# A change to a kernel

A Trainium2 kernel in raw Bass. Each change is traced through the code before it is run; then its result is given, and at the end why.

## The inputs

From the reference program:

~~~python
D_MODEL = 1024
BATCH = 1
SEQ = 512
DEPTH = 2
N_META = 16
N_EVEN = (DEPTH + 1) // 2
N_ODD = DEPTH // 2
S5_WIDTH = D_MODEL // 2
S5_GROUP = 16
S5_GROUPS = S5_WIDTH // S5_GROUP
S5_STATE = 64
S5_DT_MIN = 0.001
S5_DT_MAX = 0.1
SB_HEAD_DIM = 64
SB_WIDTH = D_MODEL // 2
SB_HEADS = SB_WIDTH // SB_HEAD_DIM
SB_BLOCK = 128
HG_WIDTH = D_MODEL
HG_DK = 128
HG_HEADS = HG_WIDTH // HG_DK
HG_DV = HG_WIDTH // HG_HEADS
HG_CHUNK = 64
D_FF = 4 * D_MODEL
IN_AB = S5_WIDTH + 3 * SB_WIDTH
IN_C = 4 * HG_WIDTH
ALPHA = (2.0 * DEPTH) ** 0.25
BETA = (8.0 * DEPTH) ** -0.25
LN_EPS = 1e-5
RMS_EPS = 1e-6
kernel_name = 'hybrid_s5_stickbreak_hgrn2_deepnorm_meta'
~~~

The reference program's inputs, by name, type and shape:

~~~text
x: float32 [1, 512, 1024]
meta: float32 [16, 1024]
w_in_ab: float32 [1, 1024, 2048]
s5_lam_re: float32 [1, 32, 64]
s5_lam_im: float32 [1, 32, 64]
s5_log_dt: float32 [1, 32]
s5_b_re: float32 [1, 32, 64, 16]
s5_b_im: float32 [1, 32, 64, 16]
s5_c_re: float32 [1, 32, 16, 64]
s5_c_im: float32 [1, 32, 16, 64]
s5_d: float32 [1, 32, 16]
s5_w_glu: float32 [1, 512, 512]
s5_b_glu: float32 [1, 512]
w_out_ab: float32 [1, 1024, 1024]
w_in_c: float32 [1, 1024, 4096]
hgrn_gamma: float32 [2, 1024]
hgrn_norm_g: float32 [1, 1024]
w_out_c: float32 [1, 1024, 1024]
ln_mix_g: float32 [2, 1024]
ln_mix_b: float32 [2, 1024]
mlp_w_up: float32 [2, 1024, 4096]
mlp_b_up: float32 [2, 4096]
mlp_w_down: float32 [2, 4096, 1024]
mlp_b_down: float32 [2, 1024]
ln_mlp_g: float32 [2, 1024]
ln_mlp_b: float32 [2, 1024]
~~~

## The kernel

This version passes the check below. Parts that the changes do not touch are left out, as marked.

~~~python
from contextlib import ExitStack
import concourse.bass as bass
from concourse import mybir
ALU = mybir.AluOpType
ACT = mybir.ActivationFunctionType
F32 = mybir.dt.float32
F32R = mybir.dt.float32r
I32 = mybir.dt.int32
P = 128
D = 1024
KC = D // P
SEQ, NMETA = 512, 16
L = SEQ + NMETA
LH = L // 2
LPAD = 640
LEAD = 112
# ... lines 17 to 20 left out
CH = 4
NCH = L // CH
NBLK = 5
NPAIR = 4
# ... lines 25 to 30 left out
STAGES = {}
# ... lines 32 to 34 left out
    for name, slots, tiles in [
        ("uqk", 6, 12), ("v", 2, 2 * NBLK), ("glu", 1, 4), ("out_ab", 4, 8),
        ("up00", 8, 16), ("down00", 8, 8), ("up01", 8, 16), ("down01", 8, 8),
        *layer1, ("g", 4, 8), ("out_c", 4, 8),
        ("up10", 8, 16), ("down10", 8, 8), ("up11", 8, 16), ("down11", 8, 8),
    ]:
# ... lines 41 to 52 left out
    for name, (_, _, _, tiles) in STAGES.items():
# ... lines 54 to 59 left out
FREE = 1
NROWS = 13
BIG = 1.0e30
UNIT_A = 432
UNIT = (UNIT_A, 400, 512)
NUNIT = 6 * NPAIR
class Chain:
    def __init__(self, eng, sem):
        self.eng, self.sem, self.count = eng, sem, 0
    def step(self, ins):
        ins.then_inc(self.sem, 1)
        self.count += 1
    def settle(self):
        self.eng.wait_ge(self.sem, self.count)
def trunk(nc, x, meta, w_in_ab, s5_lam_re, s5_lam_im, s5_log_dt, s5_b_re, s5_b_im, s5_c_re, s5_c_im,
          s5_d, s5_w_glu, s5_b_glu, w_out_ab, w_in_c, hgrn_gamma, hgrn_norm_g, w_out_c,
          ln_mix_g, ln_mix_b, mlp_w_up, mlp_b_up, mlp_w_down, mlp_b_down, ln_mlp_g, ln_mlp_b, out):
    with ExitStack() as ctx:
        def sb(name, shape, dt=F32, where=ctx):
            return where.enter_context(nc.sbuf_tensor(name, shape, dt))
        def sem(name):
# ... lines 81 to 90 stand in the diff
        hh = sb("hh", [P, KC, LEAD + L], F32R)[:, :, LEAD:]
        hl = sb("hl", [P, KC, LEAD + L], F32R)[:, :, LEAD:]
# ... lines 93 to 97 left out
        tmp = sb("tmp", [P, 2, L])
        tmq = sb("tmq", [P, 2, L])
        total = sb("total", [P, L])
        ident = sb("ident", [P, P])
# ... lines 102 to 104 left out
        cols_b = sb("cols_b", [P, 112])
        lbp = sb("lbp", [P, 8, 8])
        m0 = ExitStack()
# ... lines 108 to 122 stand in the diff
        m0x = ExitStack()
        x_tok = sb("x_tok", [P, 4, D], F32, m0x)
        meta_tok = sb("meta_tok", [NMETA, D], F32, m0x)
        m0x.close()
        er = sb("er", [P, 16, NCH], F32, m0a)
        ei = sb("ei", [P, 16, NCH], F32, m0a)
# ... lines 129 to 131 left out
        ntri = sb("ntri", [P, P], F32, m0b)
        nones = sb("nones", [P, P], F32, m0b)
        hide = sb("hide", [P, UNIT_A], F32, m0b)
        hide0 = sb("hide0", [P, 4 * NMETA], F32, m0b)
        ident_r = sb("ident_r", [P, P], F32R, m0b)
        hide_r = sb("hide_r", [P, UNIT_A], F32R, m0b)
        hide0_r = sb("hide0_r", [P, 4 * NMETA], F32R, m0b)
        al = sb("al", [P, 2, 512], F32, m0b)
        sp = sb("sp", [P, 6, 512], F32, m0b)
        sp0 = sb("sp0", [P, 2, 4 * NMETA], F32, m0b)
        w0 = sb("w0", [P, 2, 4 * NMETA], F32, m0b)
# ... lines 143 to 148 left out
        def carve(src, at, shape):
            n = 1
            for k in shape:
                n *= k
# ... lines 153 to 160 stand in the diff
        m1k = ExitStack()
        kd = sb("kd", [P, 8, LEAD + L], F32, m1k)[:, :, LEAD:]
# ... lines 163 to 166 left out
        on = kd
# ... lines 168 to 175 left out
        same = sb("same", [P, P], F32, m1)
# ... lines 177 to 187 left out
        pb = ctx.enter_context(nc.psum_tensor("pb", [P, 8, 512], F32))
# ... lines 189 to 193 left out
        def halves(ap):
            return ap.rearrange("p (a c) -> p a c", a=2)
# ... lines 196 to 212 left out
        att_consts = sem("att_consts")
# ... lines 214 to 219 left out
        mix_hi = sem("mix_hi")
        mix_ready = sem("mix_ready")
# ... lines 222 to 239 left out
        par_dve = sem("par_dve")
        par_act = sem("par_act")
# ... lines 242 to 250 stand in the diff
        added = sem("added")
        rotated = sem("rotated")
        kern_done = sem("kern_done")
        kt_copied = sem("kt_copied")
        ss_ready = sem("ss_ready")
        y_done = sem("y_done")
        s5_y = sem("s5_y")
        ge_in = sem("ge_in")
        ge_gate = sem("ge_gate")
        ge_step = sem("ge_step")
        y_ready = sem("y_ready")
        gate_ready = sem("gate_ready")
        glu_out = sem("glu_out")
        z0_ready = sem("z0_ready")
        l0_ready = sem("l0_ready")
        sp0_ready = sem("sp0_ready")
        acc0_ready = sem("acc0_ready")
        w0_ready = sem("w0_ready")
        pv0_done = sem("pv0_done")
        mask_r = sem("mask_r")
# ... lines 271 to 277 left out
        o_hi = sem("o_hi")
# ... lines 279 to 303 left out
        def emptied(name, t):
            by, n = EMPTIED[STAGES[name][2] + t]
            return emptied_by[by], n
        def free_bank(name, t):
            by, n = EMPTIED[STAGES[name][2] + t - 2]
            return emptied_by[by], n
        def out_bank(t, half):
# ... lines 311 to 344 stand in the diff
                for name, (s0, slots, t0, tiles) in STAGES.items():
                    if s0 <= c < s0 + slots:
                        sp_.wait_ge(tile_done, t0 + tiles * (c - s0 + 1) // slots)
# ... lines 348 to 396 left out
        def _(pool):
# ... lines 398 to 406 left out
            def lows_ln(n):
# ... lines 408 to 424 left out
                if n < 3:
                    for m in range(KC):
                        pool.wait_ge(ln_out, 8 * n + m + 1)
                        pool.wait_ge(ln_hi, 8 * n + m + 1)
                        pool.tensor_tensor(flat(name, hl[:, m, :]), flat(name, h[:, m, :]),
                                           flat(name, hh[:, m, :].bitcast(F32)), ALU.subtract).then_inc(ready, 1)
            pool.memset(ident[:, :], 0.0).then_inc(consts, 1)
            pool.wait_ge(consts, 1)
            pool.affine_select(out=ident[:, :], in_=ident[:, :], compare_op=ALU.not_equal, fill=1.0,
# ... lines 434 to 436 left out
            low(0)
            low(1)
# ... lines 439 to 454 stand in the diff
            pool.memset(hide0[:, :], 0.0).then_inc(att_consts, 1)
            pool.wait_ge(att_consts, 4)
            pool.affine_select(out=ntri[:, :], in_=ntri[:, :], compare_op=ALU.is_ge, fill=0.0,
                               base=0, pattern=[[-1, P]], channel_multiplier=1).then_inc(att_consts, 1)
            for c0 in (16, 160):
                pool.affine_select(out=hide[:, c0:c0 + P], in_=hide[:, c0:c0 + P], compare_op=ALU.is_gt, fill=-BIG,
                                   base=0, pattern=[[1, P]], channel_multiplier=-1).then_inc(att_consts, 1)
            hide0_v = hide0[:, :].rearrange("p (a b) -> p a b", a=4)
            pool.affine_select(out=hide0_v, in_=hide0_v, compare_op=ALU.is_gt, fill=-BIG,
                               base=0, pattern=[[0, 4], [1, NMETA]], channel_multiplier=-1).then_inc(att_consts, 1)
            pool.affine_select(out=hide[:, 0:16], in_=hide[:, 0:16], compare_op=ALU.is_gt, fill=-BIG,
                               base=P - NMETA, pattern=[[1, NMETA]], channel_multiplier=-1).then_inc(att_consts, 1)
            pool.wait_ge(att_consts, 9)
            pool.affine_select(out=hide[:, 0:16], in_=hide[:, 0:16], compare_op=ALU.is_ge, fill=-BIG,
                               base=NMETA - P, pattern=[[0, NMETA]], channel_multiplier=1).then_inc(att_consts, 1)
            for i in range(NPAIR):
                y = uqk[:, i, :]
                pool.wait_ge(s5_y, 4 + FREE)
                pool.tensor_tensor(ga[:, :], y, y, ALU.mult).then_inc(ge_step, 1)
                pool.wait_ge(ge_step, i * 5 + 1)
                pool.tensor_scalar(ga[:, :], ga[:, :], 0.044715, 1.0, ALU.mult, ALU.add).then_inc(ge_step, 1)
                pool.wait_ge(ge_step, i * 5 + 2)
                pool.tensor_tensor(ga[:, :], ga[:, :], y, ALU.mult).then_inc(ge_step, 1)
                pool.wait_ge(ge_step, i * 5 + 3)
                pool.tensor_scalar(ga[:, :], ga[:, :], -GATE_MAX / 1.5957691216057308, None, ALU.max).then_inc(ge_in, 1)
# ... lines 480 to 488 stand in the diff
                lows(name)
# ... lines 490 to 496 left out
            def out_low(i):
                pool.wait_ge(mix_hi, 4 + i + 1)
# ... lines 499 to 511 left out
        def _(pe):
# ... lines 513 to 525 left out
            def run(name, rh, rl, ready_=None, order=None, cols_=256, kcs=KC, first=0, between=None):
                s0, slots, t0, tiles = STAGES[name]
# ... lines 528 to 543 left out
            def run_after(name, n):
                s0, _, t0, _ = STAGES[name]
# ... lines 546 to 561 left out
            def run_tok(name, starts, pieces=None):
                s0, slots, t0, _ = STAGES[name]
# ... lines 564 to 626 left out
            pe.transpose(pb[:, 5, 0:112], lin_b[:, :], ident[0:112, 0:112]).then_inc(rows_t, 1)
# ... lines 628 to 630 left out
            for ri in range(2):
                for q in range(4):
                    mm = pe.transpose(pb[:, 6 + ri, q * P:(q + 1) * P], cn[:, ri, q].rearrange("p d c -> p (d c)"),
                                      ident[:, :])
# ... lines 635 to 722 stand in the diff
                         [(0, 200, 128, 128), (200, 400, 128, 328)],
                         [(0, 256, 0, NMETA), (256, 512, 0, NMETA + 256)]][s]
                for first, (c0, c1, k0, q0) in enumerate(parts):
                    for hd, ps in enumerate(halves_of):
                        pe.matmul(pb[:, 2 * s + hd, c0:c1], uqk[ps, i + 8, k0:k0 + P], uqk[ps, i + 4, q0:q0 + c1 - c0],
                                  start=first == 0, stop=False, skip_group_check=True)
                c, mask = [(288, hide_r[:, 0:288]), (P, hide_r[:, 16:144]), (P - NMETA, hide_r[:, 32:144])][s]
                for hd in range(2):
                    pe.matmul(pb[:, 2 * s + hd, 0:c], ident_r[:, :], mask, start=False, stop=False,
                              skip_group_check=True).then_inc(z_ready, 1)
            def acc(g):
                i, n, s, hd, ps = head(g)
# ... lines 735 to 743 left out
                elif s == 1:
                    later(128, 256, sa[:, 160:288], False)
                    pe.wait_ge(later_ready, 4 * i + hd + 1)
                    mm = later(256, 400, lb[:, hd, :], True)
                else:
                    later(112, 240, sb_[:, 0:P], False)
                    pe.wait_ge(later_ready, 4 * i + hd + 3)
                    mm = later(240, 512, lc[:, hd, :], True)
                mm.then_inc(acc_ready, 1)
# ... lines 753 to 780 stand in the diff
            pv_pair(NUNIT // 2 - 1)
            run("glu", hh, hl, lambda n: (y_ready, n + 1), cols_=512, kcs=4)
            run("out_ab", hh, hl, lambda n: (o_evac, n + 2) if n < 4 else (mix_ready, n - 3),
# ... lines 784 to 787 left out
            def keys(i):
                pe.wait_ge(f_ke, 2 * i + 2)
                pe.wait_ge(*emptied(f"q{i // 2}", i % 2))
# ... lines 791 to 804 left out
            def chunk_sums(i):
                vc = slice(i * P, (i + 1) * P)
# ... lines 807 to 815 left out
            def head_output(i):
                vc = slice(i * P, (i + 1) * P)
# ... lines 818 to 895 left out
        def _(act):
# ... lines 897 to 903 left out
            def run(name, empty):
                s0, slots, t0, tiles = STAGES[name]
# ... lines 906 to 933 left out
            act.activation(pt[:, 0, :], cols_b[:, 96:112], ACT.Exp).then_inc(par_act, 1)
            act.wait_ge(par_dve, 2)
            act.activation(pt[:, 3, :], pt[:, 1, :], ACT.Exp).then_inc(par_act, 1)
            act.activation(lbp[:, 3, :], lbp[:, 1, :], ACT.Exp).then_inc(par_act, 1)
            act.activation(lbp[:, 4, :], lbp[:, 2, :], ACT.Exp).then_inc(par_act, 1)
            act.wait_ge(par_dve, 3)
            act.activation(pt[:, 6, :], pt[:, 5, :], ACT.Sin).then_inc(par_act, 1)
# ... lines 941 to 946 stand in the diff
                    j, k = divmod(t, NBLK)
                    n = rows(k)
# ... lines 949 to 989 stand in the diff
                me.step(act.activation(a, a, ACT.Exp, scale=-1.0))
                me.settle()
                return act.activation(a, a, ACT.Ln, bias=1.0)
            def pre(g):
# ... lines 994 to 998 left out
                softplus_part(al[:, g % 2, 0:c], pb[:, n, 0:c]).then_inc(l_ready, 1)
            def weigh(g):
# ... lines 1001 to 1004 left out
                    act.wait_ge(pv_done, g - 2 - g % 2)
# ... lines 1006 to 1012 stand in the diff
                me.settle()
# ... lines 1014 to 1032 stand in the diff
                if n == 4:
                    gelu_gate(i)
            weigh(NUNIT - 2)
            weigh(NUNIT - 1)
            outputs(NPAIR - 1)
# ... lines 1038 to 1045 left out
            s0, _, t0, per = STAGES["glu"]
            for m in range(per):
                e = tmp[:, (t0 + m) % 2, :]
                act.wait_ge(*emptied("glu", m))
                me.step(act.activation(e, e, ACT.Exp, scale=-1.0))
                me.settle()
                me.step(act.activation(e, e, ACT.Ln, bias=1.0))
                me.settle()
                act.activation(e, e, ACT.Exp, scale=-1.0).then_inc(gate_ready, 1)
# ... lines 1055 to 1061 stand in the diff
                me.settle()
                act.activation(o, o, ACT.Exp, scale=-0.5).then_inc(guessed, 1)
            def run_ln(n, bias=None):
                name = LN_STAGE[n]
                s0, slots, t0, tiles = STAGES[name]
# ... lines 1067 to 1096 left out
            def mlp(layer):
                for half in range(2):
                    c0 = 64 + 32 * layer + 16 * half
# ... lines 1100 to 1104 left out
            def f_gate(n):
# ... lines 1106 to 1113 left out
                act.activation(lf[:, :], e, ACT.Ln, bias=lbp[:, 5, n:n + 1],
                               scale=lbp[:, 6, n:n + 1]).then_inc(f_ln, 1)
# ... lines 1116 to 1202 left out
        def _(dve):
            me = Chain(dve, dve_self)
            TT, TS, STT = dve.tensor_tensor, dve.tensor_scalar, dve.scalar_tensor_tensor
# ... lines 1206 to 1230 left out
            def step(ins):
                me.step(ins)
                me.settle()
# ... lines 1234 to 1307 left out
            def powers_times(o, k1, srcr, srci, neg, done):
                t = carve(scratch, 0, [16, k1, 16])
                pr, pi = (pw[:, k, :, 0:k1].unsqueeze(3).broadcast_to([P, 16, k1, 16]) for k in range(2))
                xr, xi = (v.unsqueeze(2).broadcast_to([P, 16, k1, 16]) for v in (srcr, srci))
                step(TT(o[:, 0], pr, xr, ALU.mult))
                step(TT(t, pi, xi, ALU.mult))
                step(TT(o[:, 0], o[:, 0], t, ALU.subtract))
                step(TT(o[:, 1], pr, xi, ALU.mult))
                step(TT(t, pi, xr, ALU.mult))
                if neg:
                    line1 = o[:, 1].rearrange("p a b c -> p (a b c)")
                    STT(line1, line1, -1.0, t.rearrange("p a b c -> p (a b c)"), ALU.mult, ALU.subtract).then_inc(done, 1)
                else:
                    TT(o[:, 1], o[:, 1], t, ALU.add).then_inc(done, 1)
                dve.wait_ge(done, 1)
            for g, ps in enumerate(halves_of):
# ... lines 1324 to 1330 stand in the diff
            n = 1
            while n < NCH:
                m = min(n, NCH - n)
                wr, wi = (ew[:, k, :].unsqueeze(2).broadcast_to([P, 16, m]) for k in (0, 1))
# ... lines 1335 to 1342 left out
                if n < NCH:
# ... lines 1344 to 1346 left out
                    me.step(TT(ew[:, 0, :], ew[:, 2, :], ew[:, 3, :], ALU.subtract))
                    step(TS(ew[:, 1, :], ew[:, 4, :], 2.0, None, ALU.mult))
            dve.wait_ge(c_turned, 1)
            for ri in range(2):
                for g, ps in enumerate(halves_of):
# ... lines 1352 to 1392 stand in the diff
                    dve.wait_ge(y_done, q - 1)
                me.step(TT(va, eq, vb, ALU.mult))
                step(TT(vc, fq, vd, ALU.mult))
                step(TT(sr, va, vc, ALU.subtract))
                me.step(TT(va, eq, vd, ALU.mult))
                step(TT(vc, fq, vb, ALU.mult))
                TT(si, va, vc, ALU.add).then_inc(ss_ready, 1)
# ... lines 1400 to 1406 stand in the diff
                dve.wait_ge(l_ready, g + 1)
                if g >= 6:
                    dve.wait_ge(acc_ready, g - 3)
                STT(sp[:, n, 0:c], pb[:, n, 0:c], 0.0, al[:, g % 2, 0:c], ALU.max, ALU.add).then_inc(sp_ready, 1)
            def later_a(g, hd):
# ... lines 1412 to 1416 left out
            def later_b(g, i, hd):
                a, b, o = sp[:, hd, :], sp[:, 2 + hd, :], lc[:, hd, :]
                dve.wait_ge(sp_ready, g + 1)
                dve.wait_ge(later_ready, 4 * i + hd + 1)
                me.step(TT(o[:, 0:P], b[:, P:256], a[:, 160:288], ALU.add))
# ... lines 1422 to 1431 stand in the diff
                soft(g)
                if s == 0:
# ... lines 1434 to 1442 stand in the diff
            outputs_low(NPAIR - 1)
            t0 = STAGES["glu"][2]
            for m in range(5):
                if m < 4:
                    dve.wait_ge(tile_done, t0 + m + 1)
                    TS(halves(tmp[:, (t0 + m) % 2, :]), dense("glu", m), cols_b[:, 48 + m:49 + m], -GATE_MAX,
                       ALU.add, ALU.max).then_inc(emptied_by["dve"], 1)
# ... lines 1450 to 1461 stand in the diff
                    hm = flat(name, h[:, t, :])
                    wait_tile(name, t)
                    STT(hm, hm, ALPHA, flat(name, tmp[:, (t0 + t) % 2, :]), ALU.mult, ALU.add).then_inc(tmp_free, 1)
            def inv_sqrt(guess, x_, t, o, n):
# ... lines 1466 to 1469 left out
            def layer_norm(n, scale, bias=None):
                name = LN_STAGE[n]
                t0 = STAGES[name][2]
# ... lines 1473 to 1498 left out
                for t in range(4, KC - 1):
# ... lines 1500 to 1503 left out
                    ins = TT(tot, tot, hm(t), ALU.add)
# ... lines 1505 to 1528 left out
            def hidden(name):
                t0 = STAGES[name][2]
# ... lines 1531 to 1679 left out
~~~

## The check

Each version is built for the chip and then run in the instruction-level simulator with its race detector on. The run must end, and the outputs must be finite and agree with the reference within bounds. A version can fail by a data race, a semaphore race, a deadlock, NaN or inf, wrong values, a read of memory that it has not written, or a refusal by the build. The simulator fills memory that was never written with NaN and refuses most reads of bytes that still belong to an earlier tile.

## Change 1, to the kernel above

~~~diff
--- before.py
+++ after.py
@@ -81,10 +81,9 @@
             return ctx.enter_context(nc.semaphore(name))
         h = sb("h", [P, KC, L])
         mi = ExitStack()
-        btt = sb("btt", [P, 2, 4, P], F32, mi)
-        kt = sb("kt", [P, 2, 4, CH, 32], F32, mi)
-        bt = sb("bt", [P, 2, 4, CH, 32], F32, mi)
-        b0r = sb("b0r", [P, 2, 4, CH, 32], F32, mi)
+        btt = sb("btt", [P, 2, CH, P], F32, mi)
+        kt = sb("kt", [P, 2, CH, 32], F32, mi)
+        bt = sb("bt", [P, 2, 2, CH, 4, 32], F32, mi)
         cm = sb("cm", [P, 2, 2, 4, 5, 32], F32, mi)
         ss = sb("ss", [P, 2, 2, 4, NCH + 1], F32, mi)
         mi.close()
@@ -108,15 +107,15 @@
         uqk = sb("uqk", [P, 12, L], F32, m0)
         v0 = sb("v0", [P, NBLK, 512], F32, m0)
         m0a = ExitStack()
-        pw = sb("pw", [P, 2, 16, 5], F32, m0a)
-        bb = sb("bb", [P, 2, 16, 16], F32, m0a)
         cn = sb("cn", [P, 2, 4, 2, 64], F32, m0a)
-        co = sb("co", [P, 2, 16, 16], F32, m0a)
         lin_a = sb("lin_a", [P, P], F32, m0a)
         lin_b = sb("lin_b", [112, P], F32, m0a)
+        bb = sb("bb", [P, 2, 16, 16], F32, m0a)
+        co = sb("co", [P, 2, 16, 16], F32, m0a)
+        pw = sb("pw", [P, 2, 16, 5], F32, m0a)
         ldt = sb("ldt", [112, 2], F32, m0a)
         pt = sb("pt", [P, 26, 16], F32, m0a)
-        wb = sb("wb", [P, 2, 16, CH, 16], F32, m0a)
+        wb = sb("wb", [P, 2, CH, 16, 16], F32, m0a)
         wc = sb("wc", [P, 2, 16, 5, 16], F32, m0a)
         group = sb("group", [P, 2], F32, m0a)
         ew = sb("ew", [P, 5, 16], F32, m0a)
@@ -153,8 +152,6 @@
             names = [f"a{k}" for k in range(len(shape))]
             return src[:, at:at + n].rearrange(f"p ({' '.join(names)}) -> p {' '.join(names)}", **dict(zip(names, shape)))
         ga, ge = tmq[:, 0, :], tmq[:, 1, :]
-        uj = [w.rearrange("p (a c) -> p a c", a=4)
-              for w in (tmp[:, 0, :], tmp[:, 1, :], total[:, :])]
         rt = [tmq[:, par, :].rearrange("p (a c) -> p a c", a=4) for par in range(2)]
         m1 = ExitStack()
         v1 = sb("v1", [P, NBLK, D], F32, m1)
@@ -242,9 +239,8 @@
         c_turned = sem("c_turned")
         wb_ready = sem("wb_ready")
         wc_ready = sem("wc_ready")
-        zeroed = sem("zeroed")
         bt_ready = sem("bt_ready")
-        uj_ready = sem("uj_ready")
+        decays_ready = sem("decays_ready")
         cm_ready = sem("cm_ready")
         bt_turned = sem("bt_turned")
         btt_copied = sem("btt_copied")
@@ -311,34 +307,16 @@
             return (4, 5, 7, 6)[t] if half else t
         block = ctx.enter_context(nc.Block())
         halves_of = [slice(0, 64), slice(64, 128)]
-        def decays(eng, q):
-            eng.memset(rt[q % 2][:, :, 0:1], 0.0)
-            return eng.tensor_copy(rt[q % 2][:, :, 1:NCH],
-                                    pt[:, 18, 4 * q:4 * q + 4].unsqueeze(2).broadcast_to([P, 4, NCH - 1]))
-        def blocks(eng, o, x_, n):
-            return eng.tensor_tensor(o.rearrange("p a k (g c) -> p (a k) g c", g=2),
-                                      x_.rearrange("p a k c -> p (a k) c").unsqueeze(2).broadcast_to([P, n, 2, 16]),
-                                      group[:, :].unsqueeze(1).unsqueeze(3).broadcast_to([P, n, 2, 16]), ALU.mult)
-        def b_blocks(eng, q):
-            for ri in range(2):
-                ins = blocks(eng, bt[:, ri], wb[:, ri, 4 * q:4 * q + 4], 4 * CH)
-            ins.then_inc(bt_ready, 1)
-            eng.wait_ge(bt_ready, q + 1)
-            for ri in range(2):
-                ins = eng.tensor_copy(b0r[:, ri], bt[:, ri, :, 0:1, :].broadcast_to([P, 4, CH, 32]))
-            return ins
-        def c_blocks(eng, q):
-            for ri in range(2):
-                ins = blocks(eng, cm[:, q % 2, ri], wc[:, ri, 4 * q:4 * q + 4], 4 * 5)
-            return ins
+        def in_chunks(v):
+            return v.rearrange("p (c j) -> p c j", j=CH)
+        def by_token(v):
+            return v.rearrange("p (j c) -> p c j", j=CH)
         def squares(m):
             return sqs[:, :] if m == 0 else tmq[:, m % 2, :]
         def gain_shift(n, m):
             layer, which = divmod(n, 2)
             g, b = 32 * which + 8 * layer + m, 32 * which + 16 + 8 * layer + m
             return cols_a[:, g:g + 1], cols_a[:, b:b + 1]
-        def y_bank(q):
-            return 4 if q == 3 else 6
         @block.sync
         def _(sp_):
             def free(c):
@@ -439,16 +417,7 @@
             lows("uqk")
             lows("v")
             pool.wait_ge(wb_ready, 1)
-            pool.wait_ge(wc_ready, 1)
-            for q in range(1, 4):
-                pool.wait_ge(bt_turned, q)
-                pool.wait_ge(kern_done, q)
-                b_blocks(pool, q)
-                if q >= 2:
-                    pool.wait_ge(y_done, q - 1)
-                    pool.wait_ge(ss_ready, q - 1)
-                decays(pool, q)
-                c_blocks(pool, q).then_inc(cm_ready, 1)
+            pool.wait_ge(c_turned, 1)
             pool.memset(ntri[:, :], -1.0).then_inc(att_consts, 1)
             pool.memset(nones[:, :], -1.0).then_inc(att_consts, 1)
             pool.memset(hide[:, :], 0.0).then_inc(att_consts, 1)
@@ -480,9 +449,10 @@
                 pool.wait_ge(ge_gate, i + 1)
                 pool.tensor_tensor(y, y, ge[:, :], ALU.mult).then_inc(ge_step, 1)
                 pool.wait_ge(ge_step, i * 5 + 4)
-                pool.tensor_copy(hh[:, i, :], y).then_inc(ge_step, 1)
+                pool.tensor_copy(in_chunks(hh[:, i, :]), by_token(y)).then_inc(ge_step, 1)
                 pool.wait_ge(ge_step, i * 5 + 5)
-                pool.tensor_tensor(hl[:, i, :], y, hh[:, i, :].bitcast(F32), ALU.subtract).then_inc(y_ready, 1)
+                pool.tensor_tensor(in_chunks(hl[:, i, :]), by_token(y), in_chunks(hh[:, i, :].bitcast(F32)),
+                                   ALU.subtract).then_inc(y_ready, 1)
             lows("glu")
             lows_ln(0)
             for name in ["up00", "down00", "up01"]:
@@ -635,88 +605,99 @@
             mm.then_inc(c_turned, 1)
             run_tok("v", [(min(b * P, L - P), P) for b in range(NBLK)])
             pe.wait_ge(*emptied("v", 9))
+            rows_of = [slice(32 * p, 32 * p + 32) for p in range(4)]
             def turn_b(q):
                 pe.wait_ge(bt_ready, q + 1)
+                if q >= 2:
+                    pe.wait_ge(kt_copied, q - 1)
+                for ri in range(2):
+                    for k in range(CH):
+                        mm = pe.transpose(pb[:, 4 + ri, k * P:(k + 1) * P], bt[:, q % 2, ri, k].rearrange("p a c -> p (a c)"), ident[:, :])
+                mm.then_inc(bt_turned, 1)
+            def inputs(q):
+                pe.wait_ge(btt_copied, q + 1)
                 if q:
-                    pe.wait_ge(kt_copied, q)
+                    pe.wait_ge(rotated, q)
                 for ri in range(2):
-                    for p in range(4):
-                        mm = pe.transpose(pb[:, 4 + ri, p * P:(p + 1) * P],
-                                          bt[:, ri, p].rearrange("p a b -> p (a b)"), ident[:, :])
-                mm.then_inc(bt_turned, 1)
+                    for k in range(CH):
+                        j = CH - 1 - k
+                        for p, ps in enumerate(rows_of):
+                            mm = pe.matmul(pb[:, p, ri * NCH:(ri + 1) * NCH], btt[ps, ri, k, :],
+                                           uqk[ps, q, j * NCH:(j + 1) * NCH], start=ri == 0 and k == 0,
+                                           stop=ri == 1 and k == CH - 1, skip_group_check=True)
+                mm.then_inc(added, 1)
+            def kernels(q):
+                pe.wait_ge(cm_ready, q + 1)
+                if q < 3:
+                    pe.wait_ge(btt_copied, q + 2)
+                for ri in range(2):
+                    for p, ps in enumerate(rows_of):
+                        mm = pe.matmul(pb[ps, 4, 0:P], bt[:, q % 2, ri, 0, p, :],
+                                       cm[:, q % 2, ri, p, 0:CH].rearrange("p a b -> p (a b)"),
+                                       start=ri == 0, stop=ri == 1, skip_group_check=True)
+                mm.then_inc(kern_done, 1)
             def outputs(q):
+                def y(t, p):
+                    return pb[rows_of[p], 6 + t // 2, (t % 2) * NCH:(t % 2 + 1) * NCH]
+                pe.wait_ge(kt_copied, q + 1)
+                if q:
+                    pe.wait_ge(s5_y, q + FREE)
+                for t in range(CH):
+                    for j in range(t + 1):
+                        for p, ps in enumerate(rows_of):
+                            pe.matmul(y(t, p), kt[ps, q % 2, t - j, :], uqk[ps, q, j * NCH:(j + 1) * NCH],
+                                      start=t % 2 == 0 and j == 0, stop=False, skip_group_check=True)
                 pe.wait_ge(ss_ready, q + 1)
-                pe.wait_ge(kt_copied, q + 1)
-                if 0 < q < 3:
-                    pe.wait_ge(s5_y, q + FREE)
-                for p in range(4):
-                    o = pb[:, y_bank(q) + p // 2, (p % 2) * NCH:(p % 2 + 1) * NCH]
-                    pe.matmul(o, kt[:, q % 2, p].rearrange("p a b -> p (a b)"), uj[q % 3][:, p, :],
-                              start=p % 2 == 0, stop=False, skip_group_check=True)
+                for t in range(CH):
                     for ri in range(2):
-                        mm = pe.matmul(o, cm[:, q % 2, ri, p, 1:5].rearrange("p a b -> p (a b)"),
-                                       ss[:, q % 2, ri, p, 0:NCH],
-                                       start=False, stop=(p % 2 == 1 and ri == 1), skip_group_check=True)
+                        for p in range(4):
+                            mm = pe.matmul(y(t, p), cm[:, q % 2, ri, p, 1 + t, :], ss[:, q % 2, ri, p, 0:NCH],
+                                           start=False, stop=t % 2 == 1 and ri == 1, skip_group_check=True)
                 mm.then_inc(y_done, 1)
             turn_b(0)
             for q in range(4):
-                pe.wait_ge(btt_copied, q + 1)
-                pe.wait_ge(uj_ready, q + 1)
-                if q:
-                    pe.wait_ge(rotated, q)
-                for ri in range(2):
-                    for p in range(4):
-                        mm = pe.matmul(pb[:, 2 * ri + p // 2, (p % 2) * NCH:(p % 2 + 1) * NCH], btt[:, ri, p, :],
-                                       uj[q % 3][:, p, :], start=p % 2 == 0, stop=p % 2 == 1, skip_group_check=True)
-                mm.then_inc(added, 1)
-                pe.wait_ge(cm_ready, q + 1)
-                for p in range(4):
-                    for ri in range(2):
-                        mm = pe.matmul(pb[:, 4, p * P:(p + 1) * P], b0r[:, ri, p].rearrange("p a b -> p (a b)"),
-                                       cm[:, q % 2, ri, p, 0:CH].rearrange("p a b -> p (a b)"),
-                                       start=(p == 0 and ri == 0), stop=(p == 3 and ri == 1), skip_group_check=True)
-                mm.then_inc(kern_done, 1)
+                inputs(q)
+                if q < 3:
+                    turn_b(q + 1)
                 if q:
                     outputs(q - 1)
-                if q < 3:
-                    turn_b(q + 1)
-            outputs(3)
+                kernels(q)
             pe.wait_ge(att_consts, 10)
             pe.wait_ge(mask_r, 3)
-            pe.wait_ge(rotated, 4)
-            pe.wait_ge(kt_copied, 4)
             def head(g):
                 i, n = divmod(g, 6)
                 s, hd = divmod(n, 2)
                 return i, n, s, hd, slice(64 * hd, 64 * hd + 64)
             def z0():
-                pe.wait_ge(s5_y, 3 + FREE)
-                for hd8 in range(8):
-                    i, hd = divmod(hd8, 2)
-                    ps = slice(64 * hd, 64 * hd + 64)
-                    pe.matmul(pb[:, 6 + hd, NMETA * i:NMETA * (i + 1)], uqk[ps, i + 8, 0:P], uqk[ps, i + 4, 0:NMETA],
-                              start=i == 0, stop=False, skip_group_check=True)
-                for hd in range(2):
-                    mm = pe.matmul(pb[:, 6 + hd, 0:4 * NMETA], ident_r[:, :], hide0_r[:, :], start=False, stop=False,
-                                   skip_group_check=True)
-                mm.then_inc(z0_ready, 1)
+                pe.wait_ge(s5_y, 4 + FREE)
+                for hd, ps in enumerate(halves_of):
+                    for i in range(NPAIR):
+                        c0 = 64 * hd + NMETA * i
+                        pe.matmul(pb[:, 6, c0:c0 + NMETA], uqk[ps, i + 8, 0:P], uqk[ps, i + 4, 0:NMETA],
+                                  start=hd == 0 and i == 0, stop=False, skip_group_check=True)
+                    pe.matmul(pb[:, 6, 64 * hd:64 * hd + 64], ident_r[:, :], hide0_r[:, :], start=False, stop=False,
+                              skip_group_check=True).then_inc(z0_ready, 1)
+                    if hd == 0:
+                        pe.wait_ge(z0_ready, 1)
             def acc0():
                 pe.wait_ge(sp0_ready, 1)
-                for hd in range(2):
-                    mm = pe.matmul(pb[:, 6 + hd, 0:4 * NMETA], ntri[:, :], sp0[:, hd, :], start=False, stop=True,
-                                   skip_group_check=True)
+                mm = pe.matmul(pb[:, 6, 0:P], ntri[:, :], sp0[:, :, :].rearrange("p a b -> p (a b)"), start=False, stop=True,
+                               skip_group_check=True)
                 mm.then_inc(acc0_ready, 1)
             def pv0():
                 pe.wait_ge(w0_ready, 1)
-                for hd8 in range(8):
-                    i, hd = divmod(hd8, 2)
-                    mm = pe.matmul(pb[64 * hd:64 * hd + 64, 7, NMETA * i:NMETA * (i + 1)], v0[:, 0, 64 * hd8:64 * hd8 + 64],
-                                   w0[:, hd, NMETA * i:NMETA * (i + 1)], start=i == 0, stop=i == 3, skip_group_check=True)
+                for i in range(NPAIR):
+                    for hd, ps in enumerate(halves_of):
+                        h8 = 2 * i + hd
+                        mm = pe.matmul(pb[ps, 6, 256 + NMETA * i:256 + NMETA * (i + 1)], v0[:, 0, 64 * h8:64 * h8 + 64],
+                                       w0[:, hd, NMETA * i:NMETA * (i + 1)], start=i == 0, stop=i == 3, skip_group_check=True)
                 mm.then_inc(pv0_done, 1)
             def z_pair(j):
                 i, s = divmod(j, 3)
-                if j == 2:
-                    pe.wait_ge(s5_y, 4 + FREE)
+                if j < 2:
+                    pe.wait_ge(rotated, 4)
+                elif j == 2:
+                    pe.wait_ge(kt_copied, 4)
                 if j >= 3:
                     pe.wait_ge(w_ready, 2 * j - 4)
                 parts = [[(0, 16, L - P, 512), (16, 160, 384, 384), (160, 432, 256, 256)],
@@ -753,28 +734,29 @@
             def pv_pair(j):
                 i, s = divmod(j, 3)
                 pe.wait_ge(w_ready, 2 * j + 2)
-                if j == 0:
-                    pe.wait_ge(w0_ready, 1)
-                elif s == 0:
+                if j and s == 0:
                     pe.wait_ge(o_evac, i)
                 parts = [[(496, 4, 0, 16), (368, 3, 16, 160), (240, 2, 160, 432)], [(112, 1, 0, 400)], [(0, 0, 0, 512)]][s]
                 for n, (c0, b, w0_, w1) in enumerate(parts):
                     for hd, ps in enumerate(halves_of):
                         h8 = 2 * i + hd
-                        mm = pe.matmul(pb[ps, 6 + i % 2, c0:512], v0[:, b, 64 * h8:64 * h8 + 64],
+                        mm = pe.matmul(pb[ps, 7 - i % 2, c0:512], v0[:, b, 64 * h8:64 * h8 + 64],
                                        w_att[:, (2 * j + hd) % 4, w0_:w1], start=s == 0 and n == 0, stop=s == 2,
                                        skip_group_check=True)
                 mm.then_inc(pv_done, 2)
-            z0()
             z_pair(0)
-            acc0()
             z_pair(1)
+            outputs(3)
             for j in range(NUNIT // 2):
                 acc(2 * j)
                 acc(2 * j + 1)
                 if j == 0:
+                    z0()
+                if j == 1:
+                    acc0()
+                if j == 2:
                     pv0()
-                else:
+                if j:
                     pv_pair(j - 1)
                 if j + 2 < NUNIT // 2:
                     z_pair(j + 2)
@@ -941,6 +923,9 @@
             act.activation(pt[:, 7, :], pt[:, 5, :], ACT.Sin, scale=0.5).then_inc(par_act, 1)
             act.preload_act_table_set(exp_ln)
             def to_uqk(t, o, par):
+                if t < 4:
+                    return act.activation(uqk[:, t, :].rearrange("p (j a c) -> p a c j", j=CH, a=2),
+                                          o.rearrange("p a (c j) -> p a c j", j=CH), ACT.Copy)
                 return act.activation(halves(uqk[:, t, :]), o, ACT.Copy, scale=64.0 ** -0.5 if t // 4 == 1 else 1.0)
             def to_tok(dst, rows=lambda k: P):
                 def empty(t, o, par):
@@ -949,41 +934,53 @@
                     return act.activation(dst[0:n, k, j * 256:(j + 1) * 256], pb[0:n, 2 * par, 0:256], ACT.Copy)
                 return empty
             run("uqk", to_uqk)
-            def u_rows(q):
-                for p in range(4):
-                    ut = uqk[32 * p:32 * p + 32, q, :].rearrange("p (c j) -> p c j", j=CH)
-                    for k in range(CH):
-                        ins = act.activation(uj[q % 3][32 * k:32 * k + 32, p, :], ut[:, :, CH - 1 - k], ACT.Copy)
-                ins.then_inc(uj_ready, 1)
-            act.wait_ge(*emptied("uqk", 11))
-            u_rows(0)
-            u_rows(1)
             run("v", to_tok(v0))
-            act.wait_ge(zeroed, 1)
-            for q in range(4):
+            def apart(o, x_):
+                for g in range(2):
+                    ins = act.activation(o[:, :, :, 16 * g:16 * g + 16], x_, ACT.Copy, scale=group[:, g:g + 1])
+                return ins
+            def b_apart(q):
+                if q >= 2:
+                    act.wait_ge(kern_done, q - 1)
+                apart(bt[:, q % 2].rearrange("p r k a c -> p (r k) a c"),
+                      wb[:, :, :, 4 * q:4 * q + 4].rearrange("p r k a c -> p (r k) a c")).then_inc(bt_ready, 1)
+            def b_turned(q):
                 act.wait_ge(bt_turned, q + 1)
                 if q:
                     act.wait_ge(added, q)
                 for ri in range(2):
                     ins = act.activation(btt[:, ri].rearrange("p a b -> p (a b)"), pb[:, 4 + ri, :], ACT.Copy)
                 ins.then_inc(btt_copied, 1)
+            def c_and_decays(q):
+                if q >= 2:
+                    act.wait_ge(y_done, q - 1)
+                    act.wait_ge(ss_ready, q - 1)
+                apart(cm[:, q % 2].rearrange("p r a k c -> p r (a k) c"),
+                      wc[:, :, 4 * q:4 * q + 4].rearrange("p r a k c -> p r (a k) c")).then_inc(cm_ready, 1)
+                act.activation(rt[q % 2][:, :, 1:NCH], pt[:, 18, 4 * q:4 * q + 4].unsqueeze(2).broadcast_to([P, 4, NCH - 1]),
+                               ACT.Copy).then_inc(decays_ready, 1)
+            act.wait_ge(wb_ready, 1)
+            b_apart(0)
+            act.wait_ge(wc_ready, 1)
+            c_and_decays(0)
+            b_turned(0)
+            b_apart(1)
+            for q in range(4):
+                if q < 3:
+                    b_turned(q + 1)
                 act.wait_ge(kern_done, q + 1)
                 if q >= 2:
                     act.wait_ge(y_done, q - 1)
-                for k in range(CH):
-                    ins = act.activation(
-                        kt[32 * k:32 * k + 32, q % 2, :, CH - 1 - k:CH, :],
-                        pb[32 * k:32 * k + 32, 4, :].rearrange("p (a t c) -> p a t c", a=4, t=CH)[:, :, 0:k + 1, :],
-                        ACT.Copy)
-                ins.then_inc(kt_copied, 1)
+                act.activation(kt[:, q % 2].rearrange("p a b -> p (a b)"), pb[:, 4, 0:P], ACT.Copy).then_inc(kt_copied, 1)
+                if q < 3:
+                    c_and_decays(q + 1)
                 if q < 2:
-                    if q == 1:
-                        act.wait_ge(y_done, 1)
-                    u_rows(q + 2)
-            act.wait_ge(att_consts, 10)
-            act.activation(ident_r[:, :], ident[:, :], ACT.Copy).then_inc(mask_r, 1)
-            act.activation(hide_r[:, :], hide[:, :], ACT.Copy).then_inc(mask_r, 1)
-            act.activation(hide0_r[:, :], hide0[:, :], ACT.Copy).then_inc(mask_r, 1)
+                    b_apart(q + 2)
+                if q == 1:
+                    act.wait_ge(att_consts, 10)
+                    act.activation(ident_r[:, :], ident[:, :], ACT.Copy).then_inc(mask_r, 1)
+                    act.activation(hide_r[:, :], hide[:, :], ACT.Copy).then_inc(mask_r, 1)
+                    act.activation(hide0_r[:, :], hide0[:, :], ACT.Copy).then_inc(mask_r, 1)
             def softplus_part(a, x_):
                 me.step(act.activation(a, x_, ACT.Abs))
                 me.settle()
@@ -1006,7 +1003,7 @@
                 act.activation(w_att[:, g % 4, 0:c], pb[:, n, 0:c], ACT.Exp).then_inc(w_ready, 1)
             def outputs(i):
                 act.wait_ge(pv_done, 6 * i + 6)
-                act.activation(hh[:, i + 4, 16:L], pb[:, 6 + i % 2, :], ACT.Copy).then_inc(o_hi, 1)
+                act.activation(hh[:, i + 4, 16:L], pb[:, 7 - i % 2, :], ACT.Copy).then_inc(o_hi, 1)
             def gelu_gate(i):
                 act.wait_ge(ge_in, i + 1)
                 me.step(act.activation(ge[:, :], ga[:, :], ACT.Exp, scale=-2.0 * 0.7978845608028654))
@@ -1014,19 +1011,22 @@
                 me.step(act.activation(ge[:, :], ge[:, :], ACT.Ln, bias=1.0))
                 me.settle()
                 act.activation(ge[:, :], ge[:, :], ACT.Exp, scale=-1.0).then_inc(ge_gate, 1)
-            act.wait_ge(z0_ready, 1)
-            softplus_part(w0[:, :, :], pb[:, 6:8, 0:4 * NMETA]).then_inc(l0_ready, 1)
+            def softplus_0():
+                act.wait_ge(z0_ready, 2)
+                softplus_part(w0[:, :, :], pb[:, 6, 0:P].rearrange("p (a b) -> p a b", a=2)).then_inc(l0_ready, 1)
             for g in range(NUNIT):
                 i, n = divmod(g, 6)
                 pre(g)
-                if g == 1:
-                    act.wait_ge(acc0_ready, 1)
-                    act.activation(w0[:, :, :], pb[:, 6:8, 0:4 * NMETA], ACT.Exp).then_inc(w0_ready, 1)
                 if g >= 2:
                     weigh(g - 2)
                 if g == 3:
+                    softplus_0()
+                if g == 5:
+                    act.wait_ge(acc0_ready, 1)
+                    act.activation(w0[:, :, :], pb[:, 6, 0:P].rearrange("p (a b) -> p a b", a=2), ACT.Exp).then_inc(w0_ready, 1)
+                if g == 7:
                     act.wait_ge(pv0_done, 1)
-                    act.activation(hh[:, 4:8, 0:NMETA], pb[:, 7, 0:4 * NMETA].rearrange("p (a b) -> p a b", a=4),
+                    act.activation(hh[:, 4:8, 0:NMETA], pb[:, 6, 256:256 + 4 * NMETA].rearrange("p (a b) -> p a b", a=4),
                                    ACT.Copy).then_inc(o_hi, 1)
                 if i and n == 2:
                     outputs(i - 1)
@@ -1055,7 +1055,7 @@
             high(s0 + 2)
             for m in range(4):
                 act.wait_ge(glu_out, m + 1)
-                act.activation(hh[:, m, :], uqk[:, m, :], ACT.Copy).then_inc(mix_hi, 1)
+                act.activation(in_chunks(hh[:, m, :]), by_token(uqk[:, m, :]), ACT.Copy).then_inc(mix_hi, 1)
             def guess_inv_sqrt(x_, o, ready_, n):
                 act.wait_ge(ready_, n)
                 me.step(act.activation(o, x_, ACT.Ln))
@@ -1324,7 +1324,7 @@
                 me.step(dve.memset(group[ps, g:g + 1], 1.0))
                 me.step(dve.memset(group[ps, 1 - g:2 - g], 0.0))
             me.settle()
-            powers_times(wb, CH, bb[:, 0], bb[:, 1], False, wb_ready)
+            powers_times(wb.rearrange("p r k a c -> p r a k c"), CH, bb[:, 0], bb[:, 1], False, wb_ready)
             step(dve.tensor_copy(ew[:, 0:2, :], pt[:, 21:23, :]))
             step(dve.memset(er[:, :, 0:1], 1.0))
             step(dve.memset(ei[:, :, 0:1], 0.0))
@@ -1352,41 +1352,31 @@
                     me.step(dve.tensor_copy(co[ps, ri], pb[ps, 6 + ri, :].rearrange("p (a g c) -> p a g c", a=16, g=2)[:, :, g, :]))
             me.settle()
             powers_times(wc, 5, co[:, 0], co[:, 1], True, wc_ready)
-            decays(dve, 0)
+            dve.memset(rt[0][:, :, 0:1], 0.0)
+            me.step(dve.memset(rt[1][:, :, 0:1], 0.0))
             dve.wait_ge(tile_done, STAGES["glu"][2])
-            b_blocks(dve, 0)
-            dve.memset(kt[:, :, :, :, :].rearrange("p a b c d -> p (a b c d)"), 0.0).then_inc(zeroed, 1)
-            c_blocks(dve, 0).then_inc(cm_ready, 1)
             me.step(dve.memset(ss[:, 0, :, :, 0:1], 0.0))
             step(dve.memset(ss[:, 1, :, :, 0:1], 0.0))
-            def pairs(v):
-                return halves(v.rearrange("p a c -> p (a c)"))
             def line(v):
                 return v.rearrange("p a c -> p (a c)")
             def outputs(q):
                 dve.wait_ge(y_done, q + 1)
-                for p in range(4):
-                    ps = slice(32 * p, 32 * p + 32)
-                    ut = uqk[ps, q, :].rearrange("p (c j) -> p c j", j=CH)
-                    for t in range(CH):
-                        ins = STT(ut[:, :, t], ut[:, :, t], cols_b[ps, 52 + q:53 + q],
-                                  pb[32 * t:32 * t + 32, y_bank(q) + p // 2, (p % 2) * NCH:(p % 2 + 1) * NCH],
-                                  ALU.mult, ALU.add)
-                ins.then_inc(s5_y, 1)
-            xr, xi = pb[:, 0:2, 0:LH], pb[:, 2:4, 0:LH]
+                y = halves(uqk[:, q, :])
+                STT(y, y, cols_b[:, 52 + q:53 + q], pb[:, 6:8, 0:LH], ALU.mult, ALU.add).then_inc(s5_y, 1)
+            xr, xi = pb[:, 0:4, 0:NCH], pb[:, 0:4, NCH:2 * NCH]
             va, vb, vc, vd = (vq[:, k] for k in range(4))
             for q in range(4):
                 eq, fq = er[:, 4 * q:4 * q + 4, :], ei[:, 4 * q:4 * q + 4, :]
                 sr, si = (ss[:, q % 2, k, :, 1:NCH + 1] for k in range(2))
                 dve.wait_ge(added, q + 1)
-                me.step(TT(pairs(va), pairs(eq), xr, ALU.mult))
-                me.step(TT(pairs(vb), pairs(fq), xi, ALU.mult))
-                me.step(TT(pairs(vc), pairs(eq), xi, ALU.mult))
-                TT(pairs(vd), pairs(fq), xr, ALU.mult).then_inc(rotated, 1)
+                me.step(TT(va, eq, xr, ALU.mult))
+                me.step(TT(vb, fq, xi, ALU.mult))
+                me.step(TT(vc, eq, xi, ALU.mult))
+                TT(vd, fq, xr, ALU.mult).then_inc(rotated, 1)
                 dve.wait_ge(rotated, q + 1)
                 me.step(TT(va, va, vb, ALU.add))
                 step(TT(vc, vc, vd, ALU.subtract))
-                dve.wait_ge(cm_ready, q + 1)
+                dve.wait_ge(decays_ready, q + 1)
                 me.step(dve.tensor_tensor_scan(line(vb), line(rt[q % 2]), line(va), 0.0, ALU.mult, ALU.add))
                 step(dve.tensor_tensor_scan(line(vd), line(rt[q % 2]), line(vc), 0.0, ALU.mult, ALU.add))
                 if q >= 2:
@@ -1400,7 +1390,6 @@
                 dve.wait_ge(ss_ready, q + 1)
                 if q:
                     outputs(q - 1)
-            outputs(3)
             def soft(g):
                 n = g % 6
                 c = UNIT[n // 2]
@@ -1422,10 +1411,12 @@
                 TT(o[:, P:272], b[:, 256:400], lb[:, hd, :], ALU.add).then_inc(later_ready, 1)
             def outputs_low(i):
                 dve.wait_ge(o_hi, i + 2)
-                TT(hl[:, i + 4, 16:L], pb[:, 6 + i % 2, :], hh[:, i + 4, 16:L].bitcast(F32),
+                TT(hl[:, i + 4, 16:L], pb[:, 7 - i % 2, :], hh[:, i + 4, 16:L].bitcast(F32),
                    ALU.subtract).then_inc(o_evac, 1)
-            dve.wait_ge(l0_ready, 1)
-            STT(sp0[:, :, :], pb[:, 6:8, 0:4 * NMETA], 0.0, w0[:, :, :], ALU.max, ALU.add).then_inc(sp0_ready, 1)
+            def soft_0():
+                dve.wait_ge(l0_ready, 1)
+                STT(sp0[:, :, :], pb[:, 6, 0:P].rearrange("p (a b) -> p a b", a=2), 0.0, w0[:, :, :], ALU.max,
+                    ALU.add).then_inc(sp0_ready, 1)
             for g in range(NUNIT):
                 i, n = divmod(g, 6)
                 s, hd = divmod(n, 2)
@@ -1434,9 +1425,13 @@
                     later_a(g, hd)
                 if s == 1:
                     later_b(g, i, hd)
-                if g == 4:
+                if g == 1:
+                    outputs(3)
+                if g == 3:
+                    soft_0()
+                if g == 7:
                     dve.wait_ge(o_hi, 1)
-                    TT(hl[:, 4:8, 0:NMETA], pb[:, 7, 0:4 * NMETA].rearrange("p (a b) -> p a b", a=4),
+                    TT(hl[:, 4:8, 0:NMETA], pb[:, 6, 256:256 + 4 * NMETA].rearrange("p (a b) -> p a b", a=4),
                        hh[:, 4:8, 0:NMETA].bitcast(F32), ALU.subtract).then_inc(o_evac, 1)
                 if i and n == 3:
                     outputs_low(i - 1)
@@ -1450,12 +1445,13 @@
                 if m >= 1:
                     n = m - 1
                     dve.wait_ge(gate_ready, n + 1)
-                    TT(uqk[:, n, :], uqk[:, n, :], tmp[:, (t0 + n) % 2, :], ALU.mult).then_inc(glu_out, 1)
+                    TT(by_token(uqk[:, n, :]), by_token(uqk[:, n, :]), in_chunks(tmp[:, (t0 + n) % 2, :]), ALU.mult).then_inc(glu_out, 1)
                     dve.wait_ge(glu_out, n + 1)
                     dve.sem_inc(tmp_free, 1)
             for m in range(4):
                 dve.wait_ge(mix_hi, m + 1)
-                TT(hl[:, m, :], uqk[:, m, :], hh[:, m, :].bitcast(F32), ALU.subtract).then_inc(mix_ready, 1)
+                TT(in_chunks(hl[:, m, :]), by_token(uqk[:, m, :]), in_chunks(hh[:, m, :].bitcast(F32)),
+                   ALU.subtract).then_inc(mix_ready, 1)
             def residual(name):
                 _, _, t0, tiles = STAGES[name]
                 for t in range(tiles):
~~~

### Trace

**Step 1. Inventory, in diff order.**
- `btt` keeps its shape (its 4 is now written `CH`), `kt`, `bt` reshaped, `b0r` gone; these alias `hh`/`hl`.
- `m0a` reordered: `cn`, `lin_a`, `lin_b`, `bb`, `co`, `pw`; `wb` becomes [P,2,CH,16,16].
- `uj` views and semaphores `zeroed`, `uj_ready` go; `decays_ready` comes.
- Helpers go; `in_chunks` and `by_token` come.
- Pool loses the S5 block work, waits `c_turned`, and writes `hh`/`hl` permuted.
- PE gets new `turn_b`, `inputs`, `kernels`, `outputs` on banks 0-7; `z0`, `acc0`, `pv0` move to bank 6; `pv_pair` uses bank `7 - i % 2`.
- ACT gets a permuted `to_uqk`, `apart`, `b_apart`, `b_turned`, `c_and_decays`, and later meta work.
- DVE reads `xr`, `xi` over banks 0-3, has one STT per output, and runs `outputs(3)` and `soft_0` inside the unit loop.

**Step 2. Permutation.** `to_uqk` maps token a*264+4c+j to column j*132+a*66+c, so step j occupies `j*NCH:(j+1)*NCH`. Both sides are [P,2,66,4]. Does every later user undo it? Pool's `hh`, `hl`, the `glu_out` product, ACT's `mix_hi` copy and DVE's `mix_ready` subtract all pair `by_token` of `uqk` with `in_chunks` of the token-order operand. The GELU is elementwise. The order is restored everywhere printed.

**Step 3. S5 arithmetic.** `turn_b` transposes `(a c)` = 4*32 = 128 columns, giving `btt` partitions 32p+c. `inputs` multiplies power k with j = 3-k. `kernels` writes [32 in, 4*32] per p, and `kt[ps, q%2, t-j, :]` meets u at step j. The state term uses `cm[..., 1+t]`. Output t lands in bank 6+t//2 at (t%2)*132; the DVE reads `pb[:, 6:8, 0:264]`, the same linear order. The removed `kt` memset is not missed, since all 128 partitions × 128 columns are copied.

**Step 4. Written bits.** In `inputs`, bank p starts only at ri=0, k=0; ri=1 finds clear bits at columns 132:264 and overwrites. In `outputs`, t=0 starts bank 6 in quadrant p, t=1 does not, and t=2 starts bank 7. `kernels` starts once per quadrant. `z0` starts once, and columns 64:128 are overwritten on first touch. `pv0` clears bank 6 only after `w0_ready`, and no accumulation continues at 0:128.

**Step 5. Row tiles sharing a bank.** The Trainium skill's PSUM page says different row tiles must not write one bank at once, with the measured error in one bank × quadrant. `inputs` gives each row tile its own bank. `z0` puts both 64-row tiles in bank 6, but `pe.wait_ge(z0_ready, 1)` holds the second until the first has completed. In `outputs`, row tile p writes only `rows_of[p]`, so tiles (32p,32p) share bank 6 in distinct quadrants. The quoted guide is stricter than the measured quadrant case. This remains a residual doubt: the measured two-TensorE error concerns the same quadrant, which never occurs between different p. The K=128 `cm` matmuls that follow use all rows.

**Step 6. Operand rules.** `apart` for B uses [P,8,4,16]: the r stride of 1024 and k stride of 256 in `wb` merge. For C it uses [P,2,20,16], where a and k merge. Scale is a `[P,1]` pointer, which ACTIVATE takes. `xr` is [P,4,132], matching `eq`, with one PSUM input per TT. The rearranged `wb` goes to `powers_times` with neg False, so the `line1` merge is not reached. Partition starts at 96 are legal tile positions.

**Step 7. S5 loop, first trips.** ACT: `b_apart(0)` gives bt_ready 1, `c_and_decays(0)` gives cm_ready 1, `b_turned(0)` awaits bt_turned 1, then `b_apart(1)`. PE: `turn_b(0)`, `inputs(0)` on btt_copied 1, `turn_b(1)` on bt_ready 2, `kernels(0)` on btt_copied 2. ACT at q=0 supplies that from bt_turned 2 and added 1. No cycle.
PE q=1: rotated 1, bt_ready 3 and kt_copied 1 come from ACT q=0; `outputs(0)` needs ss_ready 1; `kernels(1)` needs btt_copied 3.
ACT q=1: kern_done 2, then `c_and_decays(2)` on y_done 1, which PE issued before `kernels(1)`.

**Step 8. Last trips and slots.** q=2: `kt` slot 0 is rewritten after y_done 1. `cm` and `rt` slot 1 are rewritten for q=3 after y_done 2 and ss_ready 2. `bt` slot 1 for q=3 waits kern_done 2. Bank 4 under `turn_b(3)` waits kt_copied 2; under `kernels(3)`, kt_copied 3 was awaited by `outputs(2)`. `inputs(3)` waits rotated 3. `btt` waits added q.

**Step 9. Aliased memory, early.** ACT now writes `bt`, `btt` and `cm` over the x^T buffers. `run("v", ...)` precedes them, and PE's v reads precede the tiles ACT drains; ACT's `run` body is left out, so its per-tile wait is not visible. DVE still waits `tile_done` before `ss`.
Pool's constants: `ntri` 512, `nones` 512, `hide` 1728, `hide0` 256 bytes, 3008 in all, inside the 4096 bytes of `cn`; its readers end with c_turned. `ident_r`, `hide_r` and `hide0_r` reach 5504, touching `lin_a`, `lin_b` and the start of `bb` at 5120. Does `bb` still have a reader? No: ACT waited wb_ready. Lines 129-131 are left out; this sum takes `m0b` to begin where `m0a` did.

**Step 10. Aliased memory, late.** `al` reaches 9600, over `bb`, `co` and `pw`, whose last use precedes wc_ready. `sp` lies over `pt`, `wb` and `wc`; DVE writes it after l_ready, and ACT's reads of them come before `pre(0)` on an in-order engine. `w0` comes later still. `weigh(0)` needs acc_ready, which follows PE `outputs(3)` and ss_ready 4, so the last `er`/`ei` reads are over. Pool's `ga` and ACT's `ge` overlay `rt`; both follow s5_y 5. Pool's `hh` writes follow it too.
`rt` column 0 is zeroed once, while ACT writes only columns `1:NCH`; the later `me.step`/settle orders the memsets before the scan.

**Step 11. Attention startup.** `z_pair(0)` and `z_pair(1)` wait rotated 4 for banks 0-3; `z_pair(2)` waits kt_copied 4 for banks 4-5. DVE: soft(0), soft(1), `outputs(3)` on y_done 4. PE issues its `outputs(3)` before acc(0), so y_done 4 does not depend on soft. `z0` then gets s5_y 5.
ACT g=3 runs `softplus_0`, DVE g=3 `soft_0`, PE j=1 `acc0` after acc(3). ACT g=5 makes `w0`; PE j=2 runs `pv0`. acc(4) and acc(5) need pre(4) and pre(5), both ahead of that ACT wait. Weigh(4) needs pv_done 2 from `pv_pair(0)` at j=1. ACT g=7 reads after pv0_done. No cycle.

**Step 12. Banks 6 and 7.** `pv_pair(0)` takes bank 7 after `z0` has seen s5_y 5, although its own wait is gone. `pv_pair(3)` restarts bank 6 on o_evac 1, which DVE raises at g=7 after reading columns 256:320. `pv_pair(6)` takes bank 7 on o_evac 2, after `outputs_low(0)`; `pv_pair(9)` takes bank 6 on o_evac 3. The o_hi order stays meta first (g=7), then outputs(0) at g=8.

**Step 13. Forecast.** No fault follows from the printed lines. The riskiest new accesses are the diagonal row tiles of `outputs` in banks 6 and 7; `rows_of[p]` keeps them in separate quadrants. The riskiest reuse is bank 6 in `z0`, closed by `pe.wait_ge(z0_ready, 1)`. A pass is expected, with a bank conflict or hidden alias as the remaining danger.

Verdict before the run: it passes the check (chance of passing: 77 in 100).

### Result

The version passed the check. It also gave the right result on a Trainium2 chip.

## Why change 1 passed

A near version failed with a data race:

~~~text
PsumBankConflict: PSUM bank conflict (core 0): PE WRITE(pb) and the earlier PE WRITE(pb) both use PSUM bank 6, partitions 0-31, and nothing orders them: the earlier instruction is PE instruction #1372 and engine PE is only synchronized with PE instructions through #1360. PSUM collision: two Tensor Engine matmuls from different row tiles (stationary operands at SBUF partitions 0 and 64, tiling mode 64x128) write the same PSUM bank quadrant (partitions 0-127 and 0-127) without ordering. The PE array runs different row tiles of one tiling mode concurrently; on trn2 this is NRT error 1004 (PSUM_COLLISION) at 4 or more fp32 columns per matmul and silently wrong sums at 1-2 columns.
[cut]
~~~

From that version to this one:

~~~diff
--- before.py
+++ after.py
@@ -676,7 +676,8 @@
                         pe.matmul(pb[:, 6, c0:c0 + NMETA], uqk[ps, i + 8, 0:P], uqk[ps, i + 4, 0:NMETA],
                                   start=hd == 0 and i == 0, stop=False, skip_group_check=True)
-                    mm = pe.matmul(pb[:, 6, 64 * hd:64 * hd + 64], ident_r[:, :], hide0_r[:, :], start=False, stop=False,
-                                   skip_group_check=True)
-                mm.then_inc(z0_ready, 1)
+                    pe.matmul(pb[:, 6, 64 * hd:64 * hd + 64], ident_r[:, :], hide0_r[:, :], start=False, stop=False,
+                              skip_group_check=True).then_inc(z0_ready, 1)
+                    if hd == 0:
+                        pe.wait_ge(z0_ready, 1)
             def acc0():
                 pe.wait_ge(sp0_ready, 1)
@@ -1012,5 +1013,5 @@
                 act.activation(ge[:, :], ge[:, :], ACT.Exp, scale=-1.0).then_inc(ge_gate, 1)
             def softplus_0():
-                act.wait_ge(z0_ready, 1)
+                act.wait_ge(z0_ready, 2)
                 softplus_part(w0[:, :, :], pb[:, 6, 0:P].rearrange("p (a b) -> p a b", a=2)).then_inc(l0_ready, 1)
             for g in range(NUNIT):
~~~

The easiest place to break was `z0`. Its `hd` loop uses stationary rows 0:64, then 64:128, and both write all 128 partitions of `pb[:, 6, ...]`. The deciding rule is in the PSUM page and the message: matmuls from different row tiles of one tiling mode must not write one bank quadrant unordered. PE queue order does not supply that order.

The passing version puts `.then_inc(z0_ready, 1)` on the `ident_r` matmul of each `hd`, and after `hd == 0` runs `pe.wait_ge(z0_ready, 1)`. Matmuls complete in program order, so that increment covers the four 64-row matmuls before it. `softplus_0` then waits for 2, because 1 now means only half the columns.

The near version incremented once, after both halves. Its message names PE writes to bank 6, stationary partitions 0 and 64, and tiling mode 64x128. In the printed code that fits `z0`; the exact pair behind #1372 is likely one matmul of each `hd`. The full-row `ident_r` matmul between them did not count as ordering.

`outputs` also mixes row tiles in banks 6 and 7, but `rows_of[p]` gives each its own quadrant. `inputs` gives each its own bank.

The trace in hindsight. The forecast was right. Step 5 decided it: it found the two 64-row tiles in bank 6 and closed them with `pe.wait_ge(z0_ready, 1)`. Step 7 has one false attribution: "rotated 1, bt_ready 3 and kt_copied 1 come from ACT q=0". `rotated` is incremented by DVE, in `TT(vd, fq, xr, ALU.mult).then_inc(rotated, 1)`; only the other two come from ACT. DVE needs only added 1 for it, so no cycle arises. The byte sums of step 9 recount correctly. The right result on the chip answers step 5's doubt for this kernel: its diagonal row tiles shared a bank in separate quadrants without harm. Step 9 rested on the left-out body of ACT's `run` and on lines 129-131; step 10 on unseen buffer placement.

To carry over. When a change packs matmuls of one tiling mode with different stationary start partitions into one PSUM bank, check whether their output quadrants overlap; if they do, a PE wait that covers the matmuls of the first row tile, or an explicit drain, must stand between them, and where the increments change, later readers' counts must follow.
